# A change to a kernel

A Trainium2 kernel in raw Bass. Each change is traced through the code before it is run; then its result is given, and at the end why.

## The inputs

From the reference program:

~~~python
D_MODEL = 1024
BATCH = 1
SEQ = 256
DEPTH = 2
LRU_WIDTH = D_MODEL // 2
LRU_HEADS = 8
LRU_HEAD_DIM = LRU_WIDTH // LRU_HEADS
CONV_WIDTH = 4
LRU_C = 8.0
RWKV_WIDTH = D_MODEL // 2
RWKV_HEAD_DIM = 64
RWKV_HEADS = RWKV_WIDTH // RWKV_HEAD_DIM
DECAY_LORA = 64
AAA_LORA = 64
GATE_LORA = 128
RWKV_IN = 3 * RWKV_WIDTH + DECAY_LORA + AAA_LORA + GATE_LORA
EVEN_IN = 2 * LRU_WIDTH + RWKV_IN
GN_EPS = 64e-5
DIFF_HEAD_DIM = 64
DIFF_HEADS = D_MODEL // (2 * DIFF_HEAD_DIM)
DIFF_V_DIM = 2 * DIFF_HEAD_DIM
QKV_DIM = 2 * DIFF_HEADS * 2 * DIFF_HEAD_DIM + DIFF_HEADS * DIFF_V_DIM
ROPE_DIM = DIFF_HEAD_DIM // 4
ROPE_THETA = 500000.0
Q_BLOCK = 128
FFN_DIM = 2816
N_EXPERTS = 8
TOP_K = 2
EXPERT_DIM = 3584
RMS_EPS = 1e-6
F32 = jnp.float32
GRID_W = 64
CTX_LEN = 256
QBLK = 128
ROPE_THETA_2 = 10000.0
EPS = 1e-6
POOL_GROUPS = 4
POOL_CH = 64
POOL_DIM = POOL_GROUPS * POOL_CH
POOL_WINDOWS = (2, 4, 8, 16)
HEAD_DIM = 64
GQA_HEADS = 12
GQA_KV_HEADS = 4
MLA_HEADS = 8
MLA_V = 64
def setup_inputs(seed=0):
    out = dict(first_inputs(seed))
    for name, value in second_inputs(seed + 1).items():
        if name != "x":
            out[name + "_2"] = value
    return out
def setup_inputs(seed=0):
    import zlib
    import numpy as np
    out = dict(_drawn_inputs(seed))
    spreads = {}
    factors = {'e_gate_a_b': 8.0,
     'e_gate_x_b': 8.0,
     'e_k_k': 4.963,
     'e_k_a': 2.825,
     'e_gn_w': 3.714,
     'e_gn_b': 3.824,
     'o_k_norm': 3.162,
     'o_lambda_q1': 2.693,
     'o_subln': 3.998,
     'ctx_2': 3.295,
     'l0_ada_b_2': 4.057,
     'l0_norm_mix_2': 5.975,
     'l0_norm_ffn_2': 2.684,
     'l0_pool_scale_2': 5.824,
     'l0_q_gain_2': 8.0,
     'l0_k_gain_2': 8.0,
     'l1_ada_b_2': 4.533,
     'l1_norm_mix_2': 8.0,
     'l1_norm_ffn_2': 2.964,
     'l1_mla_q_a_gain_2': 8.0,
     'l1_mla_kv_a_gain_2': 8.0,
     'l1_mla_w_uq_2': 4.619,
     'l1_mla_q_gain_2': 8.0,
     'l1_mla_k_gain_2': 8.0,
     'l1_na_q_gain_2': 8.0,
     'l1_na_k_gain_2': 8.0,
     'l1_na_rpb_2': 40.765}
    for name, (base, spread) in spreads.items():
        noise = np.random.default_rng([zlib.crc32(name.encode()), seed]).standard_normal(out[name].shape)
        drawn = base * np.exp(spread * noise) if base else spread * noise
        out[name] = jnp.asarray(drawn.astype(out[name].dtype))
    for name, factor in factors.items():
        out[name] = (out[name] * factor).astype(out[name].dtype)
    return out
~~~

## The kernel

This version passes the check below. Parts that the changes do not touch are left out, as marked.

~~~python
import math
import numpy as np
import concourse.bass as bass
from concourse import mybir
from contextlib import ExitStack
P = 128
D = 1024
KD = D // P
T = 256
NT = T // P
F_FFN = 2816
N_EXP = 8
# ... lines 13 to 15 left out
FBLK = 128
NB_FFN = F_FFN // FBLK
# ... lines 18 to 26 left out
COLS = 384
# ... lines 28 to 48 left out
CAP = P
# ... lines 50 to 77 left out
def program(nc, x_in, ctx_in, pos_in, pack_in, const_in, band_in, bias_in, stream_in, out):
# ... lines 79 to 85 left out
    MUL, ADD, SUB, MAX, MIN = ALU.mult, ALU.add, ALU.subtract, ALU.max, ALU.min
    ctx = ExitStack()
    with ctx:
# ... lines 89 to 99 left out
        with nc.sbuf_tensor("arena", [P, ARENA], f32) as arena:
# ... lines 101 to 105 left out
        r_high = sb("r_high", 29696 - PARTS0, f32r)
        psum = ctx.enter_context(nc.psum_tensor("psum", [P, 8, 512], f32))
        sems = {}
        def sem(name):
            if name not in sems:
                sems[name] = ctx.enter_context(nc.semaphore(name))
            return sems[name]
# ... lines 113 to 116 left out
        def ar(o, n, spec=None, **kw):
            assert o + n <= ARENA, (o, n, ARENA)
            v = arena[:, o:o + n]
            return v.rearrange(spec, **kw) if spec else v
# ... lines 121 to 124 left out
        def vec(name, i=0, n=1):
            o = PACK[name][0] + i
            return pack[:, o:o + n]
        def mat(name):
            o, n = PACK[name]
            return pack[:, o:o + n]
# ... lines 131 to 135 left out
        x_tm = x[:, :].rearrange("p (j d) -> p j d", j=NT)
# ... lines 137 to 141 left out
        O_XN, O_HT, O_W = 0, 2048, 6144
        xn = ar(O_XN, 2048, "p (j d) -> p j d", j=NT)
        hT = ar(O_HT, 4096, "p (k t) -> p k t", k=KD)
        counts = {}
        def step(eng, ins, name):
            ins.then_inc(sem(name), 1)
            counts[name] = counts.get(name, 0) + 1
            eng.wait_ge(sem(name), counts[name])
# ... lines 150 to 162 left out
        ss, ctx_rstd = sm("ss", 4), sm("ctx_rstd", 2)
        scT = sm("scT", 16)
        mean_sq, inv_rms = sm("mean_sq", 32), sm("inv_rms", 32)
        roots, rooted = [0], [0]
        eps_col, eps_root = sm("eps_col", 1), sm("eps_root", 1)
        def inverse_root_dve(dve, ssq, width):
# ... lines 169 to 171 left out
            dve.wait_ge(sem("rms_out"), rooted[0])
# ... lines 173 to 175 left out
        def squares_act(act):
            act.activation(eps_root, eps_col, ACT.Sqrt)
            for j in range(NT):
# ... lines 179 to 181 left out
                act.activation(xn[:, j, :], x_tm[:, j, :], ACT.Square, accum_out=ss[:, j:j + 1]).then_inc(sem("x_squares"), 1)
        def tokens_root_act(act, n):
            act.wait_ge(sem("x_squares"), squares[0])
            act.activation(inv_rms[:, 0:n], ss[:, 0:n], ACT.Sqrt, scale=1.0 / D, bias=eps_col).then_inc(sem("rms_out"), 1)
        def tokens_root_dve(dve, n):
            rooted[0] += 1
            dve.wait_ge(sem("rms_out"), rooted[0])
            step(dve, dve.reciprocal(inv_rms[:, 0:n], inv_rms[:, 0:n]), "dve_step")
            return inv_rms[:, 0:n]
# ... lines 191 to 194 left out
        def norm_dve(dve, k, src, gain, shift, off, meanwhile=None, summed=False, xn=xn, rstd_ctx=None, bank=0, rooted=False):
            for j in range(0 if summed or rooted else NT):
                step(dve, dve.tensor_tensor_reduce(xn[:, j, :], src[:, j, :], src[:, j, :], 1.0, 0.0, MUL, ADD,
                                                   ss[:, j:j + 1]), "dve_step")
            n = NT if rstd_ctx is None else 2 * NT
            rstd = tokens_root_dve(dve, n) if rooted else inverse_root_dve(dve, ss[:, 0:n], D)
            if rstd_ctx is not None:
                step(dve, dve.tensor_copy(rstd_ctx, rstd[:, NT:2 * NT]), "dve_step")
            dve.tensor_scalar(xn[:, 0, :], src[:, 0, :], rstd[:, 0:1], None, MUL)
            step(dve, dve.tensor_scalar(xn[:, 1, :], src[:, 1, :], rstd[:, 1:2], None, MUL), "norm_xn")
            if meanwhile:
                meanwhile()
            for c in range(KD):
                if c % 2 == 0:
                    dve.wait_ge(sem("norm_tr"), 4 * k + c // 2 + 1)
                src_ps = psum[:, bank + c // 2, (c % 2) * T:(c % 2) * T + T]
                ins = dve.tensor_scalar(hT[:, c, off:off + T], src_ps, gain(c), shift(c) if shift else None, MUL,
                                        *([ADD] if shift else []))
# ... lines 213 to 218 stand in the diff
                step(dve, dve.tensor_tensor_reduce(xn[:, j, :], xc_tm[:, j, :], xc_tm[:, j, :], 1.0, 0.0, MUL, ADD,
                                                   ss[:, NT + j:NT + j + 1]), "dve_step")
        def idle_pe(pe, n, bank=7):
            for _ in range(n):
                pe.matmul(psum[:, bank, :], ident, cst("mask4"), start=True, stop=True)
        def norm_pe(pe, k, xn=xn, bank=0):
            pe.wait_ge(sem("norm_xn"), k + 1)
            for c in range(KD):
                for j in range(NT):
                    ins = pe.transpose(psum[:, bank + c // 2, (c % 2) * T + j * P:(c % 2) * T + j * P + P],
                                       xn[:, j, c * P:(c + 1) * P], ident)
                if c % 2:
                    ins.then_inc(sem("norm_tr"), 1)
# ... lines 232 to 235 left out
        x_hi, x_lo = [parts(o, 2048, "p (k t) -> p k t", k=KD) for o in (0, 27648)]
# ... lines 237 to 246 left out
        def gate_up_pe(pe, f, at, i):
            r, turn, blk = at
# ... lines 249 to 252 left out
            for part in range(2):
                for k in range(KD):
                    o = part * D + k * P
                    dst = psum[:, f["bank"] + b, part * n:part * n + n]
                    hi, lo = w_hi[:, b, o:o + P], w_lo[:, b, o:o + P]
# ... lines 258 to 261 left out
        def down_pe(pe, f, at, i, first, last, marks=False):
            r, turn, blk = at
            s, b, tiles = f["name"], i % 2, f["n"] // P
            pe.wait_ge(sem(s + "_h"), blk + 1)
            pe.wait_ge(f["used"][r], turn + 1)
            for j in range(tiles):
                for hf in range(2):
                    dst = psum[:, f["bank"] - 2 * tiles + 2 * j + hf, :]
                    hi, lo = [d[:, i % 4, hf * 512:(hf + 1) * 512] for d in (d_hi, d_lo)]
# ... lines 271 to 296 left out
        def split_act(act, f, at, i):
            r, turn, blk = at
            act.wait_ge(f["ready"][r], turn * 16 + 16)
# ... lines 300 to 302 left out
            if i >= 4 or f.get("ahead"):
                act.wait_ge(sem(f["name"] + "_dn"), blk - 3 + f.get("ahead", 0))
            act.activation(d_hi[:, i % 4, :], slot_of[r][:, 2 * D:3 * D], ACT.Copy).then_inc(sem(f["name"] + "_w_hi"), 1)
        def silu_act(act, f, at, i):
            r, turn, blk = at
# ... lines 308 to 312 left out
        def blocks_act(act, f, ph, t0, b0, nb):
# ... lines 314 to 322 left out
            with act.Fori(0, loops) as it:
                for u in range(RING):
# ... lines 325 to 340 stand in the diff
            dve.wait_ge(sem(s + "_silu"), blk + 1)
            up = psum[:, f["bank"] + b, n:2 * n]
# ... lines 343 to 345 left out
            dve.tensor_tensor(f["h_lo"][:, b, :], f["h"][:, b, :], f["h_hi"][:, b, :].bitcast(f32), SUB)\
               .then_inc(sem(s + "_h"), 1)
        def blocks_dve(dve, f, ph, t0, b0, nb, spread):
            def at(i, it=0):
                return place(ph, t0, b0, i, it)
            def stage(i, it=0):
                hidden_dve(dve, f, at(i, it), i)
                if i + 2 < nb:
                    split_dve(dve, f, at(i + 2, it), i + 2)
# ... lines 355 to 360 left out
            for i in range(tail, nb):
                stage(i)
                if spread and i - tail in (0, 1):
                    spread(i - tail)
        swiglu = blocks("ffn", T, 4, O_W, w_ready, w_used, x_hi, x_lo)
        def ffn_at(name, q, i):
            return place(FIRST[name] % RING, FIRST[name] // RING, q * NB_FFN, i, 0)
        def ffn_pe(pe, q, name, spread=None):
# ... lines 369 to 387 stand in the diff
                if ready:
                    act.wait_ge(sem(("norm_half", "norm_hT")[half]), ready)
                act.activation(f["x_hi"][:, ks, :], hT[:, ks, T * cond:T * cond + T], ACT.Copy).then_inc(sem("x_hi"), 1)
        def ffn_x_lo_dve(dve, f, q, cond):
            for half in range(2):
                ks = slice(4 * half, 4 * half + 4)
                dve.wait_ge(sem("x_hi"), 2 * q + half + 1)
# ... lines 395 to 404 stand in the diff
                for hf in range(2):
                    if 2 * j + hf < 2 * NT - 1:
                        out_tile_dve(dve)
                    else:
                        dve.wait_ge(sem("ffn_dn"), (q + 1) * NB_FFN)
                    add_half_dve(dve, dst, j, hf, 0, scale_row, tmp, name if hf or name != "rms_in" else "dve_step")
        def out_tile_pe(pe, n0, lhs, j, first, last):
            for hfs in ((0,), (1,)) if last else ((0, 1),):
                for k in range(KD):
                    n = n0 + k // 3
                    if first and k % 3 == 0:
# ... lines 416 to 439 left out
                step(dve, dve.tensor_tensor(tmp[:, cols], src, scale_row[:, cols], MUL), "dve_step")
                src = tmp[:, cols]
            step(dve, dve.tensor_tensor(dst[:, j, cols], dst[:, j, cols], src, ADD), name)
        def add_tile_dve(dve, dst, j, src, scale_row=None, tmp=None):
            if scale_row is not None:
                step(dve, dve.tensor_tensor(tmp, src, scale_row, MUL), "dve_step")
                src = tmp
            step(dve, dve.tensor_tensor(dst[:, j, :], dst[:, j, :], src, ADD), "dve_step")
        def out_x_dve(dve, n0, scale_row=None, tmp=None, bank=0, halves=True):
            for j in range(NT):
                for hf in range(2):
                    if hf == 0 and (halves or j + 1 < NT):
                        out_tile_dve(dve)
                    elif j + 1 == NT:
                        slot_used(dve, n0 + 2)
                    add_half_dve(dve, x_tm, j, hf, bank, scale_row, tmp, "rms_in" if hf else "dve_step")
        ADA_0 = [0, 1, 4, 6, 10, 11, ADA_SLOTS - ADA_LATE, ADA_SLOTS]
# ... lines 457 to 463 stand in the diff
        def ada_z_dve(dve, l):
            z = cond_z[l]
# ... lines 466 to 485 left out
        def ada_rows_act(act, l, slots=ADA_SLOTS):
            slot_used(act, ada_slot(l, slots - 1))
            act.activation(ada_rows[l], psum[:, 6 + l, 0:COLS], ACT.Copy).then_inc(sem("ada_rows"), 1)
        def ada_rows_dve(dve):
            slot_used(dve, ada_slot(0, ADA_SLOTS - 1))
            dve.wait_ge(sem("ada_rows"), 1)
            step(dve, dve.tensor_tensor(ada_rows[0], ada_rows[0], psum[:, 6, 0:COLS], ADD), "ada_rows")
        def ada_tr_pe(pe, l):
            pe.wait_ge(sem("ada_rows"), l + 2)
# ... lines 495 to 497 left out
        def ada_mods_dve(dve, l):
            dve.wait_ge(sem("ada_tr"), l + 1)
            b = vec(f"l{l}_ada_b_2", 0, 48).unsqueeze(2).to_broadcast([P, 48, 2])
            for c in range(COLS // P):
                parts_ps = psum[:, 6 + l, c * P:(c + 1) * P].rearrange("p (q s n) -> p s n q", q=4, n=2)
                dst = mods[:, 96 * l:96 * l + 96].rearrange("p (s c n) -> p c s n", c=COLS // P, n=2)[:, c, :, :]
                step(dve, dve.tensor_reduce(dst, parts_ps, AX.X, ADD), "dve_step")
            step(dve, dve.tensor_tensor(mod[l], mod[l], b, ADD), "dve_step")
            for which in range(2):
                g = vec(f"l{l}_norm_{('mix', 'ffn')[which]}_2", 0, 8)
                for cond in range(2):
                    o = ((l * 2 + which) * 2 + cond) * 8
                    sc = mod[l][:, 8 * (3 * which + 1):8 * (3 * which + 1) + 8, cond]
                    step(dve, dve.scalar_tensor_tensor(geff[:, o:o + 8], sc, 1.0, g, ADD, MUL), "dve_step")
# ... lines 512 to 535 left out
        def e_proj_pe(pe, s0, s1):
            if s0 == 0:
                pe.wait_ge(sem("norm_hT"), 1)
# ... lines 539 to 660 left out
        def lru_act(act):
# ... lines 662 to 673 left out
            act.activation(u2, u1, ACT.Sigmoid, scale=2.0 * math.sqrt(2.0 / math.pi)).then_inc(sem("lru_act"), 1)
# ... lines 675 to 730 left out
        def rwkv_in_act(act):
# ... lines 732 to 752 left out
            act.activation(t4, t4, ACT.Exp, scale=-1.0).then_inc(sem("rw_act"), 1)
# ... lines 754 to 793 left out
        def rwkv_pairs_pe(pe, j):
# ... lines 795 to 802 left out
            for u in range(2):
                if j:
                    pe.wait_ge(sem("rw_qev"), 4 * (j - 1) + 2 * u + 2)
                elif u == 0:
                    pe.wait_ge(sem("rw_dve"), RW_BON)
                    pe.wait_ge(sem("ada_rows"), 1)
# ... lines 809 to 1013 left out
        def rwkv_out_pe(pe):
# ... lines 1015 to 1020 left out
            def part(k, j):
# ... lines 1022 to 1045 left out
        def rwkv_out_dve(dve):
# ... lines 1047 to 1058 left out
            for c in range(4):
                S(dve.tensor_scalar(oT[:, c, :], oT[:, c, :], vec("e_gn_w", c), vec("e_gn_b", c), MUL, ADD))
            S(dve.tensor_tensor(oT, oT, bon, ADD))
            S(dve.tensor_tensor(yT[:, 4:8, :], oT, gg, MUL), "mix_fm")
            out_x_dve(dve, FIRST["e_out"], bank=2, halves=False)
# ... lines 1064 to 1073 stand in the diff
            return slot_of[r][:, half * w:half * w + w], f["hi"][:, i % f["n"], 0:w], f["lo"][:, i % f["n"], 0:w]
        def piece_act(act, f, i):
            src, hi, lo = piece(f, i)
# ... lines 1077 to 1079 left out
            if before >= 0 and before % 2 == 0:
                act.wait_ge(sem("piece_mm"), f["mm0"] + before // 2 + 1)
            elif before >= 0:
                slot_used(act, f["n0"] + before // 2)
            act.activation(hi, src, ACT.Copy).then_inc(sem("piece_hi"), 1)
        def piece_dve(dve, f, i):
# ... lines 1086 to 1094 stand in the diff
                piece_dve(dve, f, i)
        def next_pieces(f, s):
            return [i for i in (2 * s + f["n"], 2 * s + 1 + f["n"]) if i < f["pieces"]]
        def split_proj_act(act, f, dst, after):
            at = 0
            for s, w in enumerate(f["widths"]):
# ... lines 1101 to 1103 left out
                b, tiles = 4 * ((s + f["turn"]) % 2), f["tiles"][s]
                act.activation(dst[:, 0:tiles, at:at + w], psum[:, b:b + tiles, 0:w], ACT.Copy)\
                   .then_inc(sem(f["tag"] + "_ev"), 1)
                at += w
                for n in after.get(s, ()):
                    root_act(act, n)
        def split_proj_pe(pe, f):
# ... lines 1111 to 1119 stand in the diff
                    for j in range(f["tiles"][s]):
                        dst = psum[:, 4 * ((s + f["turn"]) % 2) + j, 0:w]
                        for k in range(KD // 2):
                            hi, lo = f["hi"][:, b, k * w:(k + 1) * w], f["lo"][:, b, k * w:(k + 1) * w]
                            xh, xl = f["x"](half * (KD // 2) + k, j)
                            pe.matmul(dst, xh, hi, start=(i % 2 == 0 and k == 0), stop=False)
                            pe.matmul(dst, xh, lo, start=False, stop=False)
# ... lines 1127 to 1129 left out
        def head_norm_dve(dve, v, sq, groups, width, gain):
            ssq = hn_ss[:, 0:groups]
            step(dve, dve.tensor_tensor(sq, v, v, MUL), "dve_step")
            step(dve, dve.tensor_reduce(ssq, sq, AX.X, ADD), "dve_step")
            rstd = inverse_root_dve(dve, ssq, width)
            step(dve, dve.tensor_tensor(v, v, rstd.unsqueeze(2).to_broadcast([P, groups, width]), MUL), "dve_step")
            if gain is not None:
                step(dve, dve.tensor_tensor(v, v, gain.unsqueeze(1).to_broadcast([P, groups, width]), MUL), "dve_step")
        def rope_dve(dve, x1, x2, cos, sin, tmp, shape):
            a, b = tmp
            step(dve, dve.tensor_tensor(a, x1, sin, MUL), "dve_step")
            step(dve, dve.tensor_tensor(b, x2, sin, MUL), "dve_step")
            step(dve, dve.tensor_tensor(x1, x1, cos, MUL), "dve_step")
            step(dve, dve.tensor_tensor(x2, x2, cos, MUL), "dve_step")
            step(dve, dve.tensor_tensor(x1, x1, b, SUB), "dve_step")
            step(dve, dve.tensor_tensor(x2, x2, a, ADD), "dve_step")
# ... lines 1146 to 1160 left out
        subg, subc = sm("subg", 128), sm("subc", 1)
        d_mx, d_rs, d_rc = sm("d_mx", 4), sm("d_rs", 4), sm("d_rc", 4)
        junk = sm("junk", 64)
# ... lines 1164 to 1170 stand in the diff
                step(dve, ins, name)
            S(dve.tensor_copy(posf, pos_i[:, :]))
            for j in range(NT):
# ... lines 1174 to 1187 left out
            for n, (a, b) in enumerate((("o_lambda_q1", "o_lambda_k1"), ("o_lambda_q2", "o_lambda_k2"))):
                S(dve.tensor_tensor_reduce(junk, mat(a), mat(b), 1.0, 0.0, MUL, ADD, lam2[:, n:n + 1]),
                  "df_cols" if n else "dve_step")
            S(dve.tensor_scalar(subg, mat("o_subln"), 1.0 - LAMBDA_INIT, None, MUL))
            dve.wait_ge(sem("df_sin"), 1)
            S(dve.tensor_tensor(nlam, lam2[:, 1:2], lam2[:, 0:1], SUB))
# ... lines 1194 to 1197 left out
            act.activation(rope_c, rp_a, ACT.Sin)
            act.activation(lam2, lam2, ACT.Exp).then_inc(sem("df_sin"), 1)
# ... lines 1200 to 1211 stand in the diff
                for i in next_pieces(qkv_split, s):
                    piece_dve(dve, qkv_split, i)
                if s in (2, 3, 5, 6):
                    part, j = s // 4, (s + 1) % 3 % 2
                    name = ("o_q_norm", "o_k_norm")[part]
                    dve.wait_ge(sem("qkv_ev"), s + 1)
                    v = qkv[:, j, part * D:(part + 1) * D].rearrange("p (g d) -> p g d", g=16)
                    head_norm_dve(dve, v, dsq0.rearrange("p (g d) -> p g d", g=16), 16, 64, mat(name))
# ... lines 1220 to 1222 left out
                    if j:
                        dve.sem_inc(sem("df_rope"), 1)
# ... lines 1225 to 1249 left out
            rstd = inverse_root_dve(dve, hn_ss[:, 0:16], 128)
            for j in range(NT):
                v = dO[:, j, :].rearrange("p (g d) -> p g d", g=8)
                S(dve.tensor_tensor(v, v, rstd[:, 8 * j:8 * j + 8].unsqueeze(2).to_broadcast([P, 8, P]), MUL), "df_on")
            dve.wait_ge(sem("mix_tr"), 1)
            S(dve.tensor_scalar(hT[:, 4:8, 0:T], psum[:, 2:4, :].rearrange("p b (c t) -> p (b c) t", c=2), subc, None, MUL),
              "mix_fm")
# ... lines 1257 to 1266 stand in the diff
            act.activation(dQT, psum[:, 0:4, :].rearrange("p b (c t) -> p (b c) t", c=2), ACT.Copy)\
               .then_inc(sem("q_fm"), 1)
            def exps(n):
# ... lines 1270 to 1273 left out
                for i in range(2):
                    ins = act.activation(dP[:, u, i, 0:w], psum[:, b + i, 0:w], ACT.Exp, bias=d_mx[:, b + i:b + i + 1],
                                         scale=0.125, accum_out=d_rs[:, b + i:b + i + 1])
# ... lines 1277 to 1304 left out
        def diff_pe(pe):
            split_proj_pe(pe, qkv_split)
            for part in range(2):
                pe.wait_ge(sem("df_rope"), part + 1)
                pe.wait_ge(sem("qkv_ev"), N_QKV - 1 + part)
# ... lines 1310 to 1330 left out
            def turn(n):
# ... lines 1332 to 1382 left out
        before = ar(8960, P)
# ... lines 1384 to 1393 left out
        which = ar(10144, 24, "p (n e) -> p n e", e=N_EXP)
# ... lines 1395 to 1406 left out
        def rows_hi(j, ks=slice(0, KD)):
# ... lines 1408 to 1420 left out
        def moe_gate_up_pe(pe, at, i, wait_h=True, chunk=None, ctx_part=None):
            r, turn, blk = at
# ... lines 1423 to 1427 left out
            for k in range(KD):
                hi, lo = [w[:, b, 0:2 * D].rearrange("p (g c n) -> p g c n", g=2, c=KD)[:, :, k, :] for w in (w_hi, w_lo)]
# ... lines 1430 to 1444 left out
        def moe_transpose_pe(pe, at, i):
            r, turn, blk = at
            pe.wait_ge(sem("moe_h32"), blk + 1)
            pe.transpose(psum[:, 6 + i % 2, 2 * P:3 * P], e_h[:, i % 2, :], ident).then_inc(sem("moe_tr"), 1)
        def moe_down_pe(pe, at, i):
            r, turn, blk = at
            b = i % 2
            pe.wait_ge(sem("moe_h"), blk + 1)
            pe.wait_ge(e_used[r], turn + 1)
            for hf in range(2):
                dst = psum[:, 4 + hf, :]
                hi, lo = [d[:, i % 4, hf * 512:(hf + 1) * 512] for d in (d_hi, d_lo)]
# ... lines 1457 to 1460 left out
        def moe_pe(pe):
            pe.sem_inc(sem("moe_dn"), AHEAD)
            pe.wait_ge(sem("norm_hT"), 4)
# ... lines 1464 to 1530 left out
        def moe_xe_act(act, v):
            act.wait_ge(sem("moe_gather"), 2 * v + 2)
            for dst in (xe, xe_hi):
                for c in range(4, 8):
                    ins = act.activation(dst[:, c, :], psum[:, 7, (c - 4) * CAP:(c - 3) * CAP], ACT.Copy,
                                         scale=vec("o_ln_ffn", c))
            ins.then_inc(sem("moe_xe_hi"), 1)
        def moe_silu_act(act, at, i):
            r, turn, blk = at
            act.wait_ge(sem("moe_gu"), blk + 1)
            act.activation(e_silu[:, i % 2, :], psum[:, 6 + i % 2, 0:FBLK], ACT.Silu).then_inc(sem("moe_silu"), 1)
        def moe_hi_act(act, at, i):
            r, turn, blk = at
            act.wait_ge(sem("moe_tr"), blk + 1)
            act.activation(eh_hi[:, i % 2, :], psum[:, 6 + i % 2, 2 * P:3 * P], ACT.Copy).then_inc(sem("moe_h_hi"), 1)
        def moe_act(act):
            act.wait_ge(sem("norm_xn"), 4)
# ... lines 1548 to 1557 left out
            def visit(v, more):
                def at(i, it=0):
                    return place(0, v * G_EXP, v * NB_EXP, i, it)
                def stage(i, it=0, chunk=None, ctx_part=None):
# ... lines 1562 to 1566 left out
                    if chunk is not None:
                        act.wait_ge(sem("moe_gu"), at(i, it)[2] + 1)
                        act.activation(xe[:, chunk, :], psum[:, 6 + i % 2, 3 * P:4 * P], ACT.Copy,
                                       scale=vec("o_ln_ffn", chunk))
# ... lines 1571 to 1576 left out
                for i in range(flat):
                    stage(i, 0, chunk_at(i) if more else None, None if more else ctx_part_at(i))
                    if i == 20:
                        act.activation(l0_x[1][0], hT[:, :, T:2 * T], ACT.Copy).then_inc(sem("l0_x_hi"), 1)
# ... lines 1581 to 1608 left out
        def moe_xe_dve(dve, v):
            dve.wait_ge(sem("moe_gather"), 2 * v + 1)
            gain = vec("o_ln_ffn", 0, 4).unsqueeze(2).to_broadcast([P, 4, CAP])
# ... lines 1612 to 1617 left out
            dve.tensor_tensor(xe_lo, xe, xe_hi.bitcast(f32), SUB).then_inc(sem("moe_xe"), 1)
# ... lines 1619 to 1711 left out
        def moe_dve(dve):
# ... lines 1713 to 1719 left out
            def visit(v, more):
# ... lines 1721 to 1744 left out
                if more:
                    dve.wait_ge(sem("moe_xe_hi"), v + 2)
                    dve.tensor_tensor(xe_lo, xe, xe_hi.bitcast(f32), SUB).then_inc(sem("moe_xe"), 1)
# ... lines 1748 to 1785 left out
        def attn_pe(pe, units, probs, pT, ready=None):
            u0 = at_n["pe"]
            at_n["pe"] += len(units)
            def scores(n):
# ... lines 1790 to 1792 left out
                if ready and n == ready[0]:
                    pe.wait_ge(sem(ready[1]), ready[2])
# ... lines 1795 to 1911 left out
        def l0_piece_act(act, i):
            src, hi, lo = l0_piece(i)
# ... lines 1914 to 1918 left out
        def l0_piece_dve(dve, i):
            src, hi, lo = l0_piece(i)
            dve.wait_ge(sem("piece_hi"), L0_PIECE0 + i + 1)
            dve.tensor_tensor(lo, src, hi.bitcast(f32), SUB).then_inc(sem("piece_lo"), 1)
        def l0_lo_dve(dve, cond, ks, turn):
            dve.wait_ge(sem("l0_x_hi"), turn)
            hi, lo = l0_x[cond]
# ... lines 1926 to 1947 left out
        def l0_unit_pe(pe, u):
# ... lines 1949 to 1953 left out
            for half in range(2):
                i = 2 * q + half
                pe.wait_ge(sem("piece_lo"), L0_PIECE0 + i + 1)
                for j in range(NT):
                    dst = psum[:, l0_bank(q, cond) + j, 0:COLS]
                    tk = slice(j * P, (j + 1) * P)
                    for k in range(KD // 2):
                        kk = half * (KD // 2) + k
                        hi, lo = [t[:, i % 4, k * COLS:(k + 1) * COLS] for t in (l0_hi, l0_lo)]
# ... lines 1963 to 2033 left out
        def l0_act(act):
# ... lines 2035 to 2045 left out
            for half, ready in ((slice(0, 4), "norm_half"), (slice(4, 8), "norm_hT")):
                act.wait_ge(sem(ready), 5)
                act.activation(l0_x[0][0][:, half, :], hT[:, half, 0:T], ACT.Copy).then_inc(sem("l0_x_hi"), 1)
# ... lines 2049 to 2071 left out
        def l0_heads_dve(dve, q):
# ... lines 2073 to 2080 left out
            rstd = inverse_root_dve(dve, hn_ss[:, 0:4 * n], 64).rearrange("p (j g) -> p j g", j=4)
# ... lines 2082 to 2089 left out
            dve.sem_inc(sem("l0_heads"), 1)
        def l0_dve(dve):
# ... lines 2092 to 2122 left out
            def ahead():
                split_dve(dve, swiglu, ffn_at("l0_ffn", 1, 0), 0)
                out_tile_dve(dve)
                add_x(0)
# ... lines 2127 to 2135 left out
            dve.sem_inc(sem("x_sum"), 1)
# ... lines 2137 to 2143 left out
        fB, fdiag, ftmp = ar(8192, 1024), ar(9216, 1024), ar(10240, 1024)
        def gated_ffn_pe(pe, g, q, name):
            ffn_pe(pe, q, name, lambda: spread_pe(pe, g, fdiag))
# ... lines 2147 to 2152 stand in the diff
                else:
                    spread_diag_dve(dve, layer, 5, cond, fdiag)
            ffn_dve(dve, q, name, spread)
            add_tokens(dve, q, dst, fB, fdiag, "x_final")
        low = parts(2048, 4096, "p (k t) -> p k t", k=KD)
        pair = (swiglu, dict(swiglu, x_hi=low[:, :, T:2 * T], x_lo=low[:, :, 0:T]))
        fp_tmp = ar(7168, 1024)
        N_PAIR = 2 * NB_FFN
        X_AT, CTX_TURN = 5, NB_FFN + 5
        ctx_fm = ar(27648, 2048, "p (k t) -> p k t", k=KD)
        def pair_at(i):
            n0 = FIRST["l0_ffn"]
            return place(n0 % RING, n0 // RING, NB_FFN, i, 0)
# ... lines 2166 to 2172 left out
        def pair_pe(pe):
            pe.wait_ge(sem("x_lo"), 2)
            for i in range(N_PAIR):
                half = i // NB_FFN
                if i == NB_FFN:
                    pe.wait_ge(sem("x_lo"), 3)
                gate_up_pe(pe, pair[half], pair_at(i), i)
                turn = turn_at(i)
# ... lines 2181 to 2198 left out
        def pair_act(act):
            split_act(act, swiglu, pair_at(0), 0)
            root_act(act, NT)
            act.wait_ge(sem("norm_tr"), 24)
# ... lines 2203 to 2205 left out
            for i in range(N_PAIR):
# ... lines 2207 to 2211 left out
                turn = turn_at(i)
                if turn:
                    n, c = turn
                    act.wait_ge(sem("pair_tr"), KD * n + c + 1)
                    dst, gain, shift = ((ctx_fm[:, c, :], ge(1, 0, 1, c), mod[1][:, c, 1:2]) if n else
# ... lines 2217 to 2222 left out
                if i == CTX_TURN + KD:
                    act.wait_ge(sem("pair_ev"), 2 * KD)
                    act.activation(x_hi, ctx_fm, ACT.Copy).then_inc(sem("px_hi"), 1)
        def pair_rows_dve(dve, n, src):
# ... lines 2227 to 2234 left out
            rstd = inverse_root_dve(dve, ss[:, 0:NT], D)
# ... lines 2236 to 2239 left out
        def pair_dve(dve):
            for i in range(N_PAIR):
                half = i // NB_FFN
                hidden_dve(dve, swiglu, pair_at(i), i)
                if i == NB_FFN:
                    dve.wait_ge(sem("ffn_dn"), 2 * NB_FFN)
                    for j in range(NT):
                        add_tile_dve(dve, xc_tm, j, psum[:, 2 * j:2 * j + 2, :].rearrange("p b n -> p (b n)"), fB, fp_tmp)
                    dve.sem_inc(sem("pair_sum"), 1)
# ... lines 2249 to 2257 left out
                if i == CTX_TURN + KD:
                    dve.wait_ge(sem("px_hi"), 3)
                    dve.tensor_tensor(x_lo, ctx_fm, x_hi.bitcast(f32), SUB).then_inc(sem("px_lo"), 1)
# ... lines 2261 to 2307 left out
        def l1_piece_act(act, i):
            src, hi, lo = l1_piece(i)
            if i % 2 == 0:
                slot_ready(act, n_l1 + L1_ORDER[i // 2])
            if i < 2:
                act.wait_ge(sem("ffn_gu"), 3 * NB_FFN)
                act.wait_ge(sem("ffn_dn"), 3 * NB_FFN - 2)
            elif i < 4:
                act.wait_ge(sem("ffn_dn"), 3 * NB_FFN)
# ... lines 2317 to 2321 left out
        def l1_piece_dve(dve, i):
            src, hi, lo = l1_piece(i)
            dve.wait_ge(sem("piece_hi"), L1_PIECE0 + i + 1)
            dve.tensor_tensor(lo, src, hi.bitcast(f32), SUB).then_inc(sem("piece_lo"), 1)
        def l1_unit_pe(pe, u):
            s, cond, bank = L1_UNITS[u]
            w, i0 = W_L1[s], 2 * L1_ORDER.index(s)
            xh, xl = l1_x[cond]
            for half in range(2):
                i = i0 + half
                pe.wait_ge(sem("piece_lo"), L1_PIECE0 + i + 1)
                src, hi, lo = l1_piece(i)
# ... lines 2334 to 2359 left out
        def l1_kv_pe(pe, t):
# ... lines 2361 to 2368 left out
            if t == 3:
                pe.sem_inc(w_used[n % RING], 1)
# ... lines 2371 to 2377 left out
        def l1_q_pe(pe, j, bank):
# ... lines 2379 to 2385 left out
            if j:
                pe.sem_inc(w_used[n % RING], 1)
# ... lines 2388 to 2392 left out
        def l1_pe(pe):
            pe.wait_ge(sem("px_lo"), 3)
# ... lines 2395 to 2397 left out
            pe.wait_ge(sem("px_lo"), 5)
# ... lines 2399 to 2474 left out
        def l1_act(act):
# ... lines 2476 to 2486 left out
            for half, ready in ((slice(0, 4), "norm_half"), (slice(4, 8), "norm_hT")):
                act.wait_ge(sem(ready), 7)
                act.activation(l1_x[0][0][:, half, :], hT[:, half, 0:T], ACT.Copy).then_inc(sem("px_hi"), 1)
# ... lines 2490 to 2525 left out
            act.activation(mqT[0:96], psum[0:96, 0:4, :].rearrange("p b (h t) -> p (b h) t", h=2), ACT.Copy,
                           scale=96.0 ** -0.5).then_inc(sem("l1_act"), 1)
# ... lines 2528 to 2536 left out
        def l1_rows_dve(dve, v, sq, width, gain):
# ... lines 2538 to 2542 left out
            rstd = inverse_root_dve(dve, hn_ss[:, 0:NT * g], width).rearrange("p (j g) -> p j g", j=NT)
# ... lines 2544 to 2546 left out
        def l1_dve(dve):
# ... lines 2548 to 2563 left out
            dve.wait_ge(sem("ffn_dn"), 3 * NB_FFN)
            for j in range(NT):
                add_tile_dve(dve, x_tm, j, psum[:, 2 * j:2 * j + 2, :].rearrange("p b n -> p (b n)"), fB, ftmp)
                dve.sem_inc(sem("x_sum"), 1)
# ... lines 2568 to 2570 left out
            for half in range(2):
                ks = slice(4 * half, 4 * half + 4)
                dve.wait_ge(sem("px_hi"), half + 4)
                dve.tensor_tensor(l1_x[0][1][:, ks, :], hT[:, ks, 0:T], l1_x[0][0][:, ks, :].bitcast(f32), SUB)\
                   .then_inc(sem("px_lo"), 1)
# ... lines 2576 to 2580 left out
            dve.sem_inc(sem("l1_dve"), 1)
# ... lines 2582 to 2589 left out
            dve.sem_inc(sem("l1_dve"), 1)
# ... lines 2591 to 2604 left out
            dve.sem_inc(sem("l1_dve"), 1)
# ... lines 2606 to 2611 left out
            dve.sem_inc(sem("l1_dve"), 1)
            dve.wait_ge(sem("l1_ev"), 8)
            l1_rows_dve(dve, columns(0, C_NK, 8, 64), scratch(8, 64), 64, "l1_na_k_gain_2")
            dve.sem_inc(sem("l1_dve"), 1)
# ... lines 2616 to 2620 left out
        def _(sp):
# ... lines 2622 to 2626 left out
            for dst, src, n, end in ((const, const_in, N_HEAD, N_CONST), (pack, pack_in, N_VEC, N_PACK)):
                sp.dma_start(dst[:, n:end], src[:, n:end]).then_inc(sem("pack_in"), 16)
# ... lines 2629 to 2674 left out
        def _(pe):
            pe.wait_ge(sem("head_in"), 32)
            norm_pe(pe, 0)
# ... lines 2678 to 2681 left out
            rwkv_norm_pe(pe)
            e_proj_pe(pe, N_EIN - 1, N_EIN)
            rwkv_in_pe(pe)
# ... lines 2685 to 2697 stand in the diff
            moe_pe(pe)
            l0_pe(pe)
            pair_pe(pe)
            l1_pe(pe)
            idle_pe(pe, 4, 5)
            norm_pe(pe, 7)
            idle_pe(pe, 7)
            gated_ffn_pe(pe, 5, 3, "l1_ffn")
        @block.scalar
        def _(act):
# ... lines 2708 to 2710 left out
            act.activation(lexp, lz, ACT.Exp, scale=-1.0).then_inc(sem("lru_act"), 1)
# ... lines 2712 to 2718 left out
            rwkv_in_act(act)
            rwkv_act(act)
# ... lines 2721 to 2730 stand in the diff
            moe_act(act)
            l0_act(act)
# ... lines 2733 to 2736 left out
            ffn_act(act, 7, 3, "l1_ffn")
        @block.vector
        def _(dve):
            dve.wait_ge(sem("x_in"), 16)
            norm_dve(dve, 0, x_tm, lambda c: vec("e_ln_mix", c), None, 0, lambda: dve.wait_ge(sem("head_in"), 32))
# ... lines 2742 to 2746 left out
            ctx_squares_dve(dve)
            rwkv_keys_dve(dve)
# ... lines 2749 to 2761 stand in the diff
            moe_dve(dve)
            norm_dve(dve, 4, x_tm, lambda c: ge(0, 0, 0, c), lambda c: mod[0][:, c, 0:1], 0,
# ... lines 2764 to 2767 left out
            gated_ffn_dve(dve, 5, 7, 3, 1, 0, x_tm, "l1_ffn")
def constants():
# ... lines 2770 to 2791 left out
    for g, w in enumerate((2, 4, 8, 16)):
        lo, hi = np.clip(tok - w // 2, 0, T), np.clip(tok - w // 2 + w, 0, T)
        src = np.arange(T)[:, None]
# ... lines 2795 to 2823 left out
def stream(i):
    w = np.zeros((N_STREAM, P, SLOT), np.float32)
    def columns(n0, m, widths, nk):
        at = 0
# ... lines 2828 to 2830 left out
    def rows(n0, m):
        for s in range(3):
            part = m[3 * s * P:min(3 * s + 3, KD) * P]
# ... lines 2834 to 2900 left out
~~~

## The check

Each version is built for the chip and then run in the instruction-level simulator with its race detector on. The run must end, and the outputs must be finite and agree with the reference within bounds. A version can fail by a data race, a semaphore race, a deadlock, NaN or inf, wrong values, a read of memory that it has not written, or a refusal by the build. The simulator fills memory that was never written with NaN and refuses most reads of bytes that still belong to an earlier tile.

## Change 1, to the kernel above

~~~diff
--- before.py
+++ after.py
@@ -213,6 +213,31 @@
                 if c == KD // 2 - 1:
                     ins.then_inc(sem("norm_half"), 1)
             step(dve, ins, "norm_hT")
+        rows_tm = ar(O_HT, 2048, "p (j d) -> p j d", j=NT)
+        def chunk_ps(c):
+            return psum[:, c // 2, (c % 2) * T:(c % 2) * T + T]
+        def rows_hi_act(act, k, gain, hi, name):
+            for c in range(KD):
+                if c % 2 == 0:
+                    act.wait_ge(sem("norm_tr"), 4 * k + c // 2 + 1)
+                ins = act.activation(hi[:, c, :], chunk_ps(c), ACT.Copy, scale=gain(c))
+                if c % 4 == 3:
+                    ins.then_inc(sem(name), 1)
+        def rows_lo_dve(dve, src, gain, hi, lo, hi_name, hi0, lo_name, filler, rstd_ctx=None):
+            rstd = tokens_root_dve(dve, NT if rstd_ctx is None else 2 * NT)
+            dve.tensor_scalar(rows_tm[:, 0, :], src[:, 0, :], rstd[:, 0:1], None, MUL)
+            step(dve, dve.tensor_scalar(rows_tm[:, 1, :], src[:, 1, :], rstd[:, 1:2], None, MUL), "norm_xn")
+            if rstd_ctx is not None:
+                step(dve, dve.tensor_copy(rstd_ctx, rstd[:, NT:2 * NT]), "dve_step")
+            filler()
+            for half in range(2):
+                dve.wait_ge(sem(hi_name), hi0 + half + 1)
+                for c in range(4 * half, 4 * half + 4):
+                    ins = dve.scalar_tensor_tensor(lo[:, c, :], chunk_ps(c), gain(c), hi[:, c, :].bitcast(f32), MUL, SUB)
+                if half or lo_name == "px_lo":
+                    ins.then_inc(sem(lo_name), 1)
+            dve.sem_inc(sem("norm_half"), 1)
+            dve.sem_inc(sem("norm_hT"), 1)
         def ctx_squares_dve(dve):
             dve.wait_ge(sem("ctx_in"), 32)
             for j in range(NT):
@@ -325,16 +350,17 @@
                     stage(2 + u, it)
             for i in range(tail, nb):
                 stage(i)
-        def split_dve(dve, f, at, i):
+        def split_dve(dve, f, at, i, first=0, end=3):
             r, turn, blk = at
-            for part in range(3):
+            for part in range(first, end):
                 o = part * D
                 hi, lo = [w[:, i % 2, o:o + D] if part < 2 else d[:, i % 4, :] for w, d in ((w_hi, d_hi), (w_lo, d_lo))]
                 dve.wait_ge(sem(f["name"] + "_w_hi"), blk * 3 + (part + 1))
                 ins = dve.tensor_tensor(lo, slot_of[r][:, o:o + D], hi.bitcast(f32), SUB)
                 if part == 1:
                     ins.then_inc(sem(f["name"] + "_w_lo"), 1)
-            ins.then_inc(f["used"][r], 1)
+                elif part == 2:
+                    ins.then_inc(f["used"][r], 1)
         def hidden_dve(dve, f, at, i):
             r, turn, blk = at
             s, n, b = f["name"], f["n"], i % 2
@@ -369,19 +395,20 @@
             n0 = FIRST[name]
             pe.wait_ge(sem("x_lo"), q + 1)
             blocks_pe(pe, swiglu, n0 % RING, n0 // RING, q * NB_FFN, NB_FFN, spread)
-        def ffn_act(act, k, q, name):
+        def ffn_act(act, k, q, name, gain=None):
             n0 = FIRST[name]
             split_act(act, swiglu, ffn_at(name, q, 0), 0)
-            act.wait_ge(sem("norm_tr"), 4 * k + 4)
-            ffn_x_hi_act(act, swiglu, 0, k + 1)
+            if gain:
+                rows_hi_act(act, k, gain, x_hi, "x_hi")
+            else:
+                act.wait_ge(sem("norm_tr"), 4 * k + 4)
+                ffn_x_hi_act(act, swiglu, 0, k + 1)
             split_act(act, swiglu, ffn_at(name, q, 1), 1)
             blocks_act(act, swiglu, n0 % RING, n0 // RING, q * NB_FFN, NB_FFN)
-        def ffn_norm_dve(dve, k, q, name, src, gain, shift, also=None, rstd_ctx=None):
-            def ahead():
-                split_dve(dve, swiglu, ffn_at(name, q, 0), 0)
-                if also:
-                    also()
-            norm_dve(dve, k, src, gain, shift, 0, ahead, rstd_ctx=rstd_ctx, rooted=True)
+        def first_split_dve(dve, name, q):
+            split_dve(dve, swiglu, ffn_at(name, q, 0), 0, 0, 2)
+        def ffn_norm_dve(dve, k, q, name, src, gain, shift):
+            norm_dve(dve, k, src, gain, shift, 0, lambda: first_split_dve(dve, name, q), rooted=True)
         def ffn_x_hi_act(act, f, cond, ready=None):
             for half in range(2):
                 ks = slice(4 * half, 4 * half + 4)
@@ -395,10 +422,12 @@
                 ins = dve.tensor_tensor(f["x_lo"][:, ks, :], hT[:, ks, T * cond:T * cond + T],
                                         f["x_hi"][:, ks, :].bitcast(f32), SUB)
             ins.then_inc(sem("x_lo"), 1)
-        def ffn_dve(dve, q, name, spread=None):
+        def ffn_dve(dve, q, name, spread=None, meanwhile=None):
             n0 = FIRST[name]
-            ffn_x_lo_dve(dve, swiglu, q, 0)
+            split_dve(dve, swiglu, ffn_at(name, q, 0), 0, 2, 3)
             split_dve(dve, swiglu, ffn_at(name, q, 1), 1)
+            if meanwhile:
+                meanwhile()
             blocks_dve(dve, swiglu, n0 % RING, n0 // RING, q * NB_FFN, NB_FFN, spread)
         def add_tokens(dve, q, dst, scale_row=None, tmp=None, name="rms_in"):
             for j in range(NT):
@@ -457,7 +486,7 @@
         ADA_SPLIT = ADA_0[3]
         COND_AT = 32 - 2
         cond_z = [ar(o, KD * 62, "p (k n) -> p k n", k=KD) for o in (29200, 25600)]
-        ada_rows = [ar(o, COLS) for o in (28816, 27648)]
+        ada_rows = [mat("gate_a")[:, 0:COLS], ar(27648, COLS)]
         def ada_act(act):
             act.wait_ge(sem("head_in"), 32)
             act.activation(scT, vec("cond", 0, 16), ACT.Silu).then_inc(sem("ada_silu"), 1)
@@ -1064,10 +1093,10 @@
         def rwkv_out_act(act):
             act.wait_ge(sem("rw_dve"), RW_VAR)
             act.activation(t2[:, 0, :], t2[:, 0, :], ACT.Sqrt).then_inc(sem("rw_act"), 1)
-        def split_proj(tag, name, widths, tiles, n, hi, lo, x, x_ready, piece0, done, turn=0, mm0=0):
+        def split_proj(tag, name, widths, tiles, n, hi, lo, x, piece0, done, turn=0, mm0=0):
             ph, pl = [parts(o, n * KD // 2 * COLS, "p (b n) -> p b n", b=n) for o in (hi, lo)]
             return {"tag": tag, "n0": FIRST[name], "widths": widths, "tiles": tiles, "n": n, "hi": ph, "lo": pl, "x": x,
-                    "x_ready": x_ready, "turn": turn,
+                    "turn": turn,
                     "pieces": 2 * len(widths), "piece0": piece0, "done": done, "mm0": mm0}
         def piece(f, i):
             half, r, w = i % 2, (f["n0"] + i // 2) % RING, KD // 2 * f["widths"][i // 2]
@@ -1086,9 +1115,10 @@
             src, hi, lo = piece(f, i)
             dve.wait_ge(sem("piece_hi"), f["piece0"] + i + 1)
             dve.tensor_tensor(lo, src, hi.bitcast(f32), SUB).then_inc(sem("piece_lo"), 1)
-        def first_pieces_act(act, f):
-            act.wait_ge(sem("ffn_dn"), f["done"])
-            for i in range(f["n"]):
+        def first_pieces_act(act, f, i0, i1):
+            if i0 == 0:
+                act.wait_ge(sem("ffn_dn"), f["done"])
+            for i in range(i0, i1):
                 piece_act(act, f, i)
         def first_pieces_dve(dve, f, i0, i1):
             for i in range(i0, i1):
@@ -1111,9 +1141,9 @@
             for s, w in enumerate(f["widths"]):
                 if s >= 2:
                     pe.wait_ge(sem(f["tag"] + "_ev"), s - 1)
-                if s in f["x_ready"]:
-                    pe.wait_ge(sem("px_lo"), f["x_ready"][s])
                 for half in range(2):
+                    if s == 0:
+                        pe.wait_ge(sem("px_lo"), half + 1)
                     i = 2 * s + half
                     b = i % f["n"]
                     pe.wait_ge(sem("piece_lo"), f["piece0"] + i + 1)
@@ -1164,7 +1194,7 @@
         ADA_1 = 13
         N_QKV = QKV // COLS
         qkv_split = split_proj("qkv", "qkv", [COLS] * N_QKV, [NT] * N_QKV, 4, 12288, 18432,
-                               lambda k, j: [x[:, k, j * P:(j + 1) * P] for x in (x_hi, x_lo)], {0: 2}, 0, NB_FFN)
+                               lambda k, j: [x[:, k, j * P:(j + 1) * P] for x in (x_hi, x_lo)], 0, NB_FFN)
         dsq0 = ar(24576, 1024)
         def diff_cols_dve(dve):
             def S(ins, name="dve_step"):
@@ -1200,12 +1230,7 @@
         def diff_dve(dve):
             def S(ins, name="dve_step"):
                 step(dve, ins, name)
-            for half in range(2):
-                ks = slice(4 * half, 4 * half + 4)
-                dve.wait_ge(sem("px_hi"), half + 1)
-                dve.tensor_tensor(x_lo[:, ks, :], hT[:, ks, 0:T], x_hi[:, ks, :].bitcast(f32), SUB)\
-                   .then_inc(sem("px_lo"), 1)
-            first_pieces_dve(dve, qkv_split, 2, qkv_split["n"])
+            first_pieces_dve(dve, qkv_split, 1, qkv_split["n"])
             diff_cols_dve(dve)
             ada_z_dve(dve, 1)
             for s in range(N_QKV):
@@ -1257,10 +1282,9 @@
             ada_mods_dve(dve, 1)
             out_x_dve(dve, FIRST["o_out"])
         def diff_act(act):
-            act.wait_ge(sem("norm_tr"), 12)
-            for half, ready in ((slice(0, 4), "norm_half"), (slice(4, 8), "norm_hT")):
-                act.wait_ge(sem(ready), 3)
-                act.activation(x_hi[:, half, :], hT[:, half, 0:T], ACT.Copy).then_inc(sem("px_hi"), 1)
+            first_pieces_act(act, qkv_split, 0, 1)
+            rows_hi_act(act, 2, lambda c: vec("o_ln_mix", c), x_hi, "px_hi")
+            first_pieces_act(act, qkv_split, 1, qkv_split["n"])
             diff_cols_act(act)
             split_proj_act(act, qkv_split, qkv, {s: [16] for s in (2, 3, 5, 6)})
             act.wait_ge(sem("heads_tr"), 1)
@@ -2147,6 +2171,7 @@
         def gated_ffn_dve(dve, g, k, q, layer, cond, dst, name):
             ffn_norm_dve(dve, k, q, name, dst, lambda c: ge(layer, 1, cond, c),
                          lambda c: mod[layer][:, 24 + c, cond:cond + 1])
+            ffn_x_lo_dve(dve, swiglu, q, 0)
             def spread(turn):
                 if turn:
                     spread_out_dve(dve, g, fB)
@@ -2685,13 +2710,13 @@
             rwkv_pe(pe)
             rwkv_out_pe(pe)
             ada_pe(pe, 0, ADA_0[6], ADA_0[7])
-            norm_pe(pe, 1)
+            norm_pe(pe, 1, rows_tm)
             ada_tr_pe(pe, 0)
-            idle_pe(pe, 8)
+            idle_pe(pe, 6)
             ffn_pe(pe, 0, "e_ffn")
             idle_pe(pe, 4)
-            norm_pe(pe, 2)
-            idle_pe(pe, 5)
+            norm_pe(pe, 2, rows_tm)
+            idle_pe(pe, 4)
             diff_pe(pe)
             idle_pe(pe, 3, 5)
             norm_pe(pe, 3)
@@ -2721,10 +2746,9 @@
             rwkv_out_act(act)
             squares_act(act)
             tokens_root_act(act, 2 * NT)
-            ffn_act(act, 1, 0, "e_ffn")
+            ffn_act(act, 1, 0, "e_ffn", lambda c: vec("e_ln_ffn", c))
             squares_act(act)
             tokens_root_act(act, NT)
-            first_pieces_act(act, qkv_split)
             diff_act(act)
             squares_act(act)
             tokens_root_act(act, NT)
@@ -2749,13 +2773,14 @@
             rwkv_in_dve(dve)
             rwkv_dve(dve)
             rwkv_out_dve(dve)
-            ffn_norm_dve(dve, 1, 0, "e_ffn", x_tm, lambda c: vec("e_ln_ffn", c), None, lambda: ada_rows_dve(dve),
-                         ctx_rstd)
-            ada_mods_dve(dve, 0)
-            ffn_dve(dve, 0, "e_ffn")
+            def ahead():
+                ada_rows_dve(dve)
+                first_split_dve(dve, "e_ffn", 0)
+            rows_lo_dve(dve, x_tm, lambda c: vec("e_ln_ffn", c), x_hi, x_lo, "x_hi", 0, "x_lo", ahead, ctx_rstd)
+            ffn_dve(dve, 0, "e_ffn", None, lambda: ada_mods_dve(dve, 0))
             add_tokens(dve, 0, x_tm)
-            norm_dve(dve, 2, x_tm, lambda c: vec("o_ln_mix", c), None, 0,
-                     lambda: first_pieces_dve(dve, qkv_split, 0, 2), rooted=True)
+            rows_lo_dve(dve, x_tm, lambda c: vec("o_ln_mix", c), x_hi, x_lo, "px_hi", 0, "px_lo",
+                        lambda: first_pieces_dve(dve, qkv_split, 0, 1))
             dve.wait_ge(sem("ctx_in"), 32)
             diff_dve(dve)
             norm_dve(dve, 3, x_tm, lambda c: vec("o_ln_ffn", c), None, 0, None, rooted=True)
~~~

### Trace

1. Inventory, in diff order.
- `rows_tm` (arena 2048..4096, the front of `hT`), `chunk_ps`, `rows_hi_act`, `rows_lo_dve`: PSUM banks 0-3, semaphores `norm_tr`, `norm_xn`, `x_hi`/`px_hi`, `x_lo`/`px_lo`, `norm_half`, `norm_hT`.
- `split_dve` gains a part range. `ffn_act` gains `gain`. `ffn_norm_dve` does parts 0-1. `ffn_dve` does part 2 and loses `ffn_x_lo_dve`, which `gated_ffn_dve` now calls.
- `ada_rows[0]` moves from arena 28816 to pack `gate_a`.
- `split_proj` drops `x_ready`; PE waits `px_lo` per half at s=0. The piece ranges split as 0..1 and 1..4.
- `norm_pe` 1 and 2 read `rows_tm`; idle counts drop to 6 and 4. `ada_mods_dve` moves inside `ffn_dve`.

2. Why `rows_tm` instead of `xn`? `x_hi` is `parts(0, 2048)`, and other offsets such as 12288 and 27648 follow the arena numbering, so it plausibly covers `xn`. ACT writes `x_hi[:, 0]` after bank 0's transposes while PE still transposes later chunks. Their source is now 2048..4096, disjoint from 0..2048. The squares that ACT wrote into `xn` are read by nobody, and ACT waits for `x_squares` in `tokens_root_act` before it writes `x_hi`. Disjoint.

3. Who still reads 2048..4096 when DVE writes `rows_tm`? For norm 1, `out_x_dve` ended with `slot_used(dve, n0 + 2)`, so the out-projection on PE is finished. For norm 2, `add_half_dve` follows `ffn_dn` at 22, and norm 1's transposes came before that on PE, whose matmuls complete in program order per the Trainium skill's TensorE page. Earlier tenants of the range are in omitted lines.

4. Norm 1 counts. `norm_xn` becomes 2 by `step`, and PE waits k+1=2. PE raises `norm_tr` to 5, 6, 7, 8. ACT at c=0,2,4,6 waits 4+0+1=5, 6, 7, 8. ACT raises `x_hi` at c=3 to 1 and c=7 to 2. DVE waits 1, then 2. `x_lo` rises only in half 1, to 1, and `ffn_pe` waits q+1=1. Norm 2: `norm_tr` 9..12, `px_hi` 1,2, `px_lo` 1,2. All counts meet.

5. PSUM sharing. ACT reads bank 0 after `norm_tr` 5 while PE writes bank 1. DVE reads banks 0,1 after hi count 1, when ACT has moved to banks 2,3. DVE reads banks 2,3 after hi count 2. Idle matmuls use bank 7. No two engines meet in a bank.

6. QKV starts after half of the lo work: is that early? At s=0 half 0, PE waits `px_lo` 1 and writes banks 4*0+j = 0,1. DVE and ACT are done with chunks 0-3, which are exactly banks 0,1. PE uses k=0..3 of `x_hi`/`x_lo`. Half 1 waits `px_lo` 2 before using k=4..7. s=1 uses banks 4,5, after that wait. The half count equals the bank split, so this closes.

7. Operands. `scalar_tensor_tensor(lo, chunk_ps, gain, hi, MUL, SUB)` has one tensor in PSUM, one in SBUF and a pointer scalar in SBUF; the Trainium skill's PSUM page permits one PSUM tensor input for VectorE. The result is ps*gain-hi, the required low part. ACT Copy with a `[P,1]` scale already occurs in `moe_xe_act`. All start at partition 0.

8. `split_dve` counts for e_ffn, blk 0. `split_act` raises `ffn_w_hi` three times. DVE parts 0,1 wait 1 and 2, and part 1 raises `ffn_w_lo`. Part 2 later waits 3 and raises `used[r]`. Default calls still raise both once. For the last FFN, `ffn_norm_dve` does 0-1, `ffn_x_lo_dve` follows, then `ffn_dve` does part 2. The l0 path's `ahead` uses the full default split; the visible `pair_dve` does not call `ffn_dve`.

9. Deadlock on norm 1? DVE: `norm_xn`, ctx copy, `ada_rows_dve`, two split parts, wait `x_hi`. ACT: squares, root, `split_act` 0, rows. PE: `ada_pe`, transposes, then `ada_tr_pe` waiting `ada_rows` 2. DVE's `ada_rows` increment needs the last ada slot, which PE passed before norm 1, and ACT's first increment, which rwkv already required. No cycle.
Norm 2: ACT does piece 0 before rows, and DVE's filler needs only `piece_hi` 1. ACT then does pieces 1..3 and DVE pieces 1..3. PE half 0 needs `piece_lo` 1, half 1 needs 2. The order runs through.

10. Does `x_lo` (27648..29696) overwrite something live? `cond_z[0]` is 29200..29696. Its last matmuls precede norm 1's transposes on PE, and `x_lo` is written after `norm_tr`. Old `ada_rows[0]` at 28816..29200 would have been hit while `ada_tr_pe` reads it; it now sits in `gate_a`. That range's width and last readers are not printed; its name and the LRU phase suggest it is finished before rwkv.

11. `ada_mods_dve` inside `ffn_dve`: it reads bank 6 after `ada_tr` 1. The FFN uses banks 4,5 for gate/up and 0-3 for down, with idle in 7. PE's `ada_tr_pe` precedes `ffn_pe`, so the wait is met. `mods` and `geff` are needed only after the FFN.

12. `norm_hT` bookkeeping. `step(dve, ins, "norm_hT")` uses `counts`, but `dve.sem_inc(sem("norm_hT"), 1)` does not raise `counts`. After norms 0,1,2 the semaphore is 3 and `counts` 1. At norm 3 the last hT write brings 4, but DVE waits for 2, already met. DVE therefore no longer waits for its own c=7 write. Does a DVE access depend on it? Other engines wait absolute counts: `moe_pe` 4, `l0_act` 5, `l1_act` 7, `ffn_x_hi_act` 8, matching the true totals.
Visible DVE readers of hT go through ACT: `l0_lo_dve` waits `l0_x_hi`, l1 waits `px_hi` 4 and 5, `ffn_x_lo_dve` waits `x_hi`. The second-half ACT increments follow the `norm_hT` wait, so the c=7 write is ordered. The start of `moe_dve` (1713-1719) and parts of `l0_dve` are not printed; a direct DVE read of hT there, ahead of any wait that covers the write, would race.

13. Can the `sem_inc` calls be mistaken by a waiter? No printed wait for `norm_hT` or `norm_half` at 2 or 3 guards data any more; the old wait at 3 in `diff_act` is removed. The visible later waits need norm 3 onward, all raised by DVE in turn.

14. Weighing. Handoffs, banks and counts close. The riskiest new access is PE's write of banks 0,1 beside DVE's reads of 2,3, closed by `pe.wait_ge(sem("px_lo"), half + 1)`. What remains is the weakened self-wait of step 12, harmful only through an unprinted DVE access, and the unprinted `gate_a` lifetime. The forecast is a pass, with a data race as the likeliest alternative.

Verdict before the run: it passes the check (chance of passing: 75 in 100).

### Result

The version passed the check. It also gave the right result on a Trainium2 chip.

## Why change 1 passed

A near version failed with a data race:

~~~text
RaceCondition: Single-core race (core 0)
WRITE(r_high) without proper synchronization with prior op READ(arena) which is PE instruction #1277, but this WRITE is only synchronized with PE instructions through #1276.
Prior Instruction I-1803 :  PE Matmult wait:S[ada_rows]>=2 out=[dt.float32@psum_set+3072:[[4096, 128], [1, 128]]] in=[dt.float32@const_set:[[2376, 128], [1, 128]], dt.float32@arena_set+28816:[[29805, 128], [1, 128]]] start_tensor_calc=True stop_tensor_calc=True is_transpose=True tile_size=(128, 128) tile_position=(0, 0) 
[cut]
~~~

From that version to this one:

~~~diff
--- before.py
+++ after.py
@@ -487,5 +487,5 @@
         COND_AT = 32 - 2
         cond_z = [ar(o, KD * 62, "p (k n) -> p k n", k=KD) for o in (29200, 25600)]
-        ada_rows = [ar(o, COLS) for o in (28816, 27648)]
+        ada_rows = [mat("gate_a")[:, 0:COLS], ar(27648, COLS)]
         def ada_act(act):
             act.wait_ge(sem("head_in"), 32)
~~~

The change could most easily have broken at the low half of the FFN input. `rows_lo_dve` now writes `x_lo` (27648 to 29696) during norm 1. Chunk c starts at 27648 + 256c. The old `ada_rows[0]`, 28816 to 29200, therefore lies under chunks 4, 5 and 6.

DVE reaches those writes after `x_hi` 2, which follows `norm_tr` 8 and so only norm 1's transposes. `ada_tr_pe` comes after them on PE and reads `ada_rows[0]`; no wait orders that read before the DVE writes. The line that keeps it right is `ada_rows = [mat("gate_a")[:, 0:COLS], ar(27648, COLS)]`, which moves the rows out of the arena.

The near version kept 28816. Its message names a write to `r_high` against PE #1277, a transpose waiting `ada_rows` >= 2, reading arena+28816 into psum+3072 (bank 6), with synchronization only through #1276. The message does not name the writer; it is likely the chunk 4 or 5 write.

The earlier kernel also used 28816, but there `ada_mods_dve(dve, 0)`, with its `ada_tr` wait, stood before `ffn_dve`, which wrote `x_lo`. The rule, that a semaphore must order PE's read before DVE's overwrite, comes from the message and from the engines' separate instruction streams in the Trainium skill's architecture page.

The trace in hindsight. The forecast was right. Step 10 decided it: it places `x_lo` at 27648 to 29696, sees that the old rows "would have been hit while `ada_tr_pe` reads it", and closes this with the move to `gate_a`. Step 14 named the banks 0,1 handoff as riskiest, while the near version's run failed at step 10's place.

Step 10 on `gate_a`'s last readers, step 3 on earlier tenants of 2048 to 4096, and step 12 on unprinted DVE reads of `hT` rested on left-out lines. The pass settles these for the simulated run; the chip result was also right. Step 12's count stands: at norm 3 DVE waits for 2 while the semaphore reaches 4.

To carry over. When a buffer write is moved ahead of a block that held a cross-engine wait, list every live buffer whose addresses the written range overlaps, and find for each the wait that still orders its last reader before the write, or the line that moves it away.
